# Moving the in-place add of two raw weight blocks from the Pool engine to an accumulating DMA, with the weight-sum semaphores renumbered

A Trainium2 kernel in raw Bass, reviewed for correctness before it was run.

## The reference

~~~python
import math
import jax, jax.numpy as jnp
from jax import lax
import numpy as np
D_MODEL = 1024
BATCH = 1
SEQ = 512
DEPTH = 2
DEC_BATCH = 8
DEC_SEQ = 16
PAST_LEN = 128
CHUNK = 64
N_EVEN = (DEPTH + 1) // 2
N_ODD = DEPTH // 2
N_HEADS = 8
N_KV_HEADS = 2
Q_PER_KV = N_HEADS // N_KV_HEADS
HEAD_DIM = 64
ATTN_WIDTH = N_HEADS * HEAD_DIM
KV_WIDTH = N_KV_HEADS * HEAD_DIM
WINDOW = 128
WINDOW_CHUNKS = WINDOW // CHUNK
N_BUCKETS = 32
MAX_DISTANCE = 128
CONV_WIDTH = D_MODEL // 2
CONV_K = 3
IN_WIDTH = ATTN_WIDTH + 2 * KV_WIDTH + 3 * CONV_WIDTH
MIX_WIDTH = ATTN_WIDTH + CONV_WIDTH
SPLIT_POINTS = (ATTN_WIDTH, ATTN_WIDTH + KV_WIDTH, ATTN_WIDTH + 2 * KV_WIDTH,
                ATTN_WIDTH + 2 * KV_WIDTH + CONV_WIDTH, ATTN_WIDTH + 2 * KV_WIDTH + 2 * CONV_WIDTH)
POOL_SIZES = (2, 4, 8, 16)
POOL_GROUPS = len(POOL_SIZES)
POOL_GROUP = D_MODEL // POOL_GROUPS
POOL_MAX = max(POOL_SIZES)
D_FF = 2816
EPS = 1e-6
NEG = -1e30
kernel_name = "hybrid_streaming_encoder_step"
def rms_norm(x, g):
    xf = x.astype(jnp.float32)
    y = xf * lax.rsqrt(jnp.mean(xf * xf, axis=-1, keepdims=True) + EPS)
    return (y * g.astype(jnp.float32)).astype(x.dtype)
def swiglu(h, w_gate, w_up, w_down):
    return (jax.nn.silu(h @ w_gate) * (h @ w_up)) @ w_down
def rel_bucket(rel):
    half = N_BUCKETS // 2
    ret = jnp.where(rel > 0, half, 0)
    n = jnp.abs(rel)
    max_exact = half // 2
    nf = jnp.maximum(n, 1).astype(jnp.float32)
    large = max_exact + (jnp.log(nf / max_exact) / math.log(MAX_DISTANCE / max_exact)
                         * (half - max_exact)).astype(jnp.int32)
    large = jnp.minimum(large, half - 1)
    return ret + jnp.where(n < max_exact, n, large)
def rel_bias(q_pos, k_pos, table):
    b = rel_bucket(k_pos[None, :] - q_pos[:, None])
    bias = jnp.take(table, b, axis=0).astype(jnp.float32)
    return jnp.transpose(bias, (2, 0, 1)).reshape(N_KV_HEADS, Q_PER_KV, q_pos.shape[0], k_pos.shape[0])
def attend(q, k, v, bias, key_valid, sinks):
    s = jnp.einsum('bnqhgd,bnkhd->bnhgqk', q, k).astype(jnp.float32) * (HEAD_DIM ** -0.5) + bias
    if key_valid is not None:
        s = jnp.where(key_valid[None, :, None, None, None, :], s, NEG)
    sink = sinks.astype(jnp.float32).reshape(N_KV_HEADS, Q_PER_KV)[:, :, None, None]
    m = jnp.maximum(jnp.max(s, axis=-1, keepdims=True), sink)
    p = jnp.exp(s - m)
    w = p / (jnp.sum(p, axis=-1, keepdims=True) + jnp.exp(sink - m))
    return jnp.einsum('bnhgqk,bnkhd->bnqhgd', w.astype(v.dtype), v)
def attn_prompt(q, k, v, sinks, table):
    B, S = q.shape[:2]
    nc = S // CHUNK
    kb_len = WINDOW + CHUNK
    qb = q.reshape(B, nc, CHUNK, N_KV_HEADS, Q_PER_KV, HEAD_DIM)
    def band(t):
        tp = jnp.pad(t, ((0, 0), (WINDOW, 0), (0, 0), (0, 0)))
        tp = tp.reshape(B, nc + WINDOW_CHUNKS, CHUNK, N_KV_HEADS, HEAD_DIM)
        return jnp.concatenate([tp[:, j:j + nc] for j in range(WINDOW_CHUNKS + 1)], axis=2)
    offs = jnp.arange(kb_len) - WINDOW
    bias = rel_bias(jnp.arange(CHUNK), offs, table)
    k_pos = jnp.arange(nc)[:, None] * CHUNK + offs[None, :]
    out = attend(qb, band(k), band(v), bias, k_pos >= 0, sinks)
    return out.reshape(B, S, ATTN_WIDTH)
def attn_sample(q, k, v, ck, cv, t0, sinks, table):
    B, T = q.shape[:2]
    kk = jnp.concatenate([ck, k], axis=1)
    vv = jnp.concatenate([cv, v], axis=1)
    q_pos = t0 + jnp.arange(T)
    k_pos = t0 - ck.shape[1] + jnp.arange(kk.shape[1])
    bias = rel_bias(q_pos, k_pos, table)
    out = attend(q[:, None], kk[:, None], vv[:, None], bias, None, sinks)
    return out.reshape(B, T, ATTN_WIDTH)
def short_conv(u, hist, w):
    T = u.shape[1]
    up = jnp.concatenate([hist, u], axis=1)
    y = sum(w[j] * up[:, j:j + T] for j in range(CONV_K))
    return y, up[:, -(CONV_K - 1):]
def pool_mix(h, hist, t0, w_pool, scale):
    B, T, _ = h.shape
    lh = hist.shape[1]
    hp = jnp.concatenate([hist, h], axis=1)
    cs = jnp.pad(jnp.cumsum(hp.astype(jnp.float32), axis=1), ((0, 0), (1, 0), (0, 0)))
    t = jnp.arange(T)
    end = lh + 1 + t
    hf = h.astype(jnp.float32)
    diffs = []
    for g, w in enumerate(POOL_SIZES):
        sl = slice(g * POOL_GROUP, (g + 1) * POOL_GROUP)
        cnt = jnp.minimum(t0 + t + 1, w)
        csg = cs[..., sl]
        mean = (jnp.take(csg, end, axis=1) - jnp.take(csg, end - cnt, axis=1)) / cnt[:, None].astype(jnp.float32)
        diffs.append(mean - hf[..., sl])
    d = jnp.stack(diffs, axis=2).astype(h.dtype)
    y = jnp.einsum('btgc,gce->btge', d, w_pool).reshape(B, T, D_MODEL) * scale
    return y, hp[:, -(POOL_MAX - 1):]
def trunk(x, cache_k, cache_v, cache_conv, cache_pool, t0, norm_g, ffn_w_gate, ffn_w_up, ffn_w_down,
          mix_w_in, mix_w_out, conv_w, attn_sinks, rel_bias_table, pool_w, pool_scale, final_norm_g):
    first = cache_k is None
    B, T = x.shape[:2]
    new_k, new_v, new_conv, new_pool = [], [], [], []
    for layer in range(DEPTH):
        x = x + 0.5 * swiglu(rms_norm(x, norm_g[layer, 0]), ffn_w_gate[layer, 0], ffn_w_up[layer, 0], ffn_w_down[layer, 0])
        h = rms_norm(x, norm_g[layer, 1])
        if layer % 2 == 0:
            e = layer // 2
            q, k, v, bg, cg, xi = jnp.split(h @ mix_w_in[e], SPLIT_POINTS, axis=-1)
            q = q.reshape(B, T, N_KV_HEADS, Q_PER_KV, HEAD_DIM)
            k = k.reshape(B, T, N_KV_HEADS, HEAD_DIM)
            v = v.reshape(B, T, N_KV_HEADS, HEAD_DIM)
            if first:
                a = attn_prompt(q, k, v, attn_sinks[e], rel_bias_table)
                keep = min(WINDOW, T)
                new_k.append(k[:, -keep:])
                new_v.append(v[:, -keep:])
                hist = jnp.zeros((B, CONV_K - 1, CONV_WIDTH), h.dtype)
            else:
                a = attn_sample(q, k, v, cache_k[e], cache_v[e], t0, attn_sinks[e], rel_bias_table)
                new_k.append(k)
                new_v.append(v)
                hist = cache_conv[e]
            c, conv_state = short_conv(cg * xi, hist, conv_w[e])
            new_conv.append(conv_state)
            x = x + jnp.concatenate([a, bg * c], axis=-1) @ mix_w_out[e]
        else:
            o = layer // 2
            hist = jnp.zeros((B, 0, D_MODEL), h.dtype) if first else cache_pool[o]
            p, pool_state = pool_mix(h, hist, t0, pool_w[o], pool_scale[o])
            new_pool.append(pool_state)
            x = x + p
        x = x + 0.5 * swiglu(rms_norm(x, norm_g[layer, 2]), ffn_w_gate[layer, 1], ffn_w_up[layer, 1], ffn_w_down[layer, 1])
    return (rms_norm(x, final_norm_g), jnp.stack(new_k), jnp.stack(new_v), jnp.stack(new_conv), jnp.stack(new_pool))
def setup_inputs(seed: int = 0) -> dict:
    key = jax.random.key(seed)
    ks = jax.random.split(key, 20)
    f32 = jnp.float32
    def nrm(k, shape, s):
        return s * jax.random.normal(k, shape, f32)
    lc = min(WINDOW, PAST_LEN)
    return {
        "x_prompt": nrm(ks[0], (BATCH, SEQ, D_MODEL), 1.0),
        "x_sample": nrm(ks[1], (DEC_BATCH, DEC_SEQ, D_MODEL), 1.0),
        "cache_attn_k": nrm(ks[2], (N_EVEN, DEC_BATCH, lc, N_KV_HEADS, HEAD_DIM), 1.0),
        "cache_attn_v": nrm(ks[3], (N_EVEN, DEC_BATCH, lc, N_KV_HEADS, HEAD_DIM), 1.0),
        "cache_conv": nrm(ks[4], (N_EVEN, DEC_BATCH, CONV_K - 1, CONV_WIDTH), 1.0),
        "cache_pool": nrm(ks[5], (N_ODD, DEC_BATCH, POOL_MAX - 1, D_MODEL), 1.0),
        "norm_g": 1.0 + nrm(ks[6], (DEPTH, 3, D_MODEL), 0.05),
        "ffn_w_gate": nrm(ks[7], (DEPTH, 2, D_MODEL, D_FF), D_MODEL ** -0.5),
        "ffn_w_up": nrm(ks[8], (DEPTH, 2, D_MODEL, D_FF), D_MODEL ** -0.5),
        "ffn_w_down": nrm(ks[9], (DEPTH, 2, D_FF, D_MODEL), D_FF ** -0.5),
        "mix_w_in": nrm(ks[10], (N_EVEN, D_MODEL, IN_WIDTH), D_MODEL ** -0.5),
        "mix_w_out": nrm(ks[11], (N_EVEN, MIX_WIDTH, D_MODEL), MIX_WIDTH ** -0.5),
        "conv_w": nrm(ks[12], (N_EVEN, CONV_K, CONV_WIDTH), CONV_K ** -0.5),
        "attn_sinks": nrm(ks[13], (N_EVEN, N_HEADS), 0.5),
        "rel_bias_table": nrm(ks[14], (N_BUCKETS, N_HEADS), 0.5),
        "pool_w": nrm(ks[15], (N_ODD, POOL_GROUPS, POOL_GROUP, POOL_GROUP), POOL_GROUP ** -0.5),
        "pool_scale": 1.0 + nrm(ks[16], (N_ODD, D_MODEL), 0.1),
        "final_norm_g": 1.0 + nrm(ks[17], (D_MODEL,), 0.05),
    }
def reference(x_prompt, x_sample, cache_attn_k, cache_attn_v, cache_conv, cache_pool, norm_g, ffn_w_gate, ffn_w_up,
              ffn_w_down, mix_w_in, mix_w_out, conv_w, attn_sinks, rel_bias_table, pool_w, pool_scale, final_norm_g):
    y_prompt, k_p, v_p, conv_p, pool_p = trunk(
        x_prompt, None, None, None, None, 0, norm_g, ffn_w_gate, ffn_w_up, ffn_w_down,
        mix_w_in, mix_w_out, conv_w, attn_sinks, rel_bias_table, pool_w, pool_scale, final_norm_g)
    y_sample, k_s, v_s, conv_s, pool_s = trunk(
        x_sample, cache_attn_k, cache_attn_v, cache_conv, cache_pool, PAST_LEN, norm_g, ffn_w_gate, ffn_w_up, ffn_w_down,
        mix_w_in, mix_w_out, conv_w, attn_sinks, rel_bias_table, pool_w, pool_scale, final_norm_g)
    return (y_prompt, y_sample, k_p, v_p, conv_p, pool_p, k_s, v_s, conv_s, pool_s)
_drawn_inputs = setup_inputs
def setup_inputs(seed=0):
    import zlib
    import numpy as np
    out = dict(_drawn_inputs(seed))
    spreads = {}
    factors = {'attn_sinks': 35.656, 'rel_bias_table': 2.917}
    for name, (base, spread) in spreads.items():
        noise = np.random.default_rng([zlib.crc32(name.encode()), seed]).standard_normal(out[name].shape)
        drawn = base * np.exp(spread * noise) if base else spread * noise
        out[name] = __import__('jax').numpy.asarray(drawn.astype(out[name].dtype))
    for name, factor in factors.items():
        out[name] = (out[name] * factor).astype(out[name].dtype)
    return out
~~~

## The kernel before

This version passed the check below.

Parts that the change does not touch are left out, as marked.

~~~python
from contextlib import ExitStack
import numpy as np
import concourse.bass as bass
from concourse import mybir
F32 = mybir.dt.float32
F32R = mybir.dt.float32r
ACT = mybir.ActivationFunctionType
ALU = mybir.AluOpType
AX = mybir.AxisListType
P = 128
D_MODEL, D_FF = 1024, 2816
SEQ, STREAMS, T_NEW = 512, 8, 16
TOKENS = SEQ + STREAMS * T_NEW
HALF = TOKENS // 2
KT = D_MODEL // P
FT = D_FF // P
GROUPS = (4, 6, 6, 6)
PLAIN = GROUPS[0]
FAST = FT - PLAIN
SLOTS = 6
NEXT_TILES = {(0, 3): (0, 0), (1, 3): (0, 1), (2, 3): (1, 0), (3, 1): (1, 1)}
PAIRS = KT // 2
SEVEN = (1, 2)
assert sum(GROUPS) == FT and max(GROUPS) == SLOTS
CHUNK, WINDOW, HD = 64, 128, 64
NCHUNK = SEQ // CHUNK
PAST = 128
EPS = 1e-6
SCALE = HD ** -0.5
POOL_SIZES = (2, 4, 8, 16)
HIST = 15
BAND = 2 * P + 32
NBUCKETS = 32
LINE = 256
CONV_T = 4
IN_CHUNK = {"ffn0": 0, "mix": 30, "ffn1": 39, "ffn2": 69, "pool": 99, "ffn3": 100}
SPLIT_CHUNK = {"ffn0": 0, "mix": 4, "ffn1": 13, "ffn2": 17, "pool": 21, "ffn3": 22}
IN_UNIT = {"ffn0": 0, "mix": 8, "ffn1": 26, "ffn2": 34, "ffn3": 42}
OUT_UNIT = {"ffn0": 0, "mix": 32, "ffn1": 48, "ffn2": 80, "pool": 112, "ffn3": 128}
OUT_CHUNK = {"ffn0": 0, "mix": 16, "ffn1": 24, "ffn2": 40, "ffn3": 56}
OUT_LANDED = {"ffn0": (0, 16), "mix": (128, 48), "ffn1": (320, 16), "ffn2": (448, 16), "ffn3": (576, 16)}
FFN_INDEX = {"ffn0": 0, "ffn1": 1, "ffn2": 2, "ffn3": 3}
NORM = {"ffn0": 0, "mix": 1, "ffn1": 2, "ffn2": 3, "pool": 4, "ffn3": 5, "end": 6}
SPLIT_NORM = {0: 0, 1: 1, 2: 2, 3: 3, 5: 4}
ROWS_NORM = {4: 0, 6: 1}
FFN_PHASE = ("ffn0", "ffn1", "ffn2", "ffn3")
AFTER = {"ffn0": "mix", "mix": "ffn1", "ffn1": "ffn2", "ffn2": "pool", "pool": "ffn3", "ffn3": "end"}
V_REST, V_SCALE, V_CONV, V_ROWS = 48, 56, 64, 76
WARM = (5, 5, 5)
MIX_CHUNKS = [("kv", 0), ("q", 0), ("q", 1), ("conv", 0), ("conv", 1), ("conv", 2), ("conv", 3), ("gate", 0), ("gate", 1)]
PAIRED = [(a, h) for i in range(4) for h in (0, 1) for a in (2 * i, 2 * i + 1)]
HALVES = [(a, h) for h in (0, 1) for a in range(8)]
MIX_UNITS = [(0, 0), (0, 1)] + [(2 * i + 1 + a, h) for i in range(4) for h in (0, 1) for a in (0, 1)]
ATTN_UNITS = NCHUNK + STREAMS // 2
END_TURNS = [(tile, 0, P) for tile in range(5)]
ROW_TURNS = [(0, 0, P), (1, 0, P), (2, 0, P // 2), (2, P // 2, P), (3, 0, P), (4, 0, P)]
ATTN_FROM = 3
DVE_KEEPS = (3, 4, 7)
STEPS = []
# ... lines 60 to 64 left out
N_STEPS = len(STEPS)
CHAIN_BANK = {0: (4, 5), 2: (4, 5), 3: (4, 5), 5: (4, 5), 1: (6, 6), 4: (7, 7), 6: (7, 7)}
# ... lines 67 to 83 left out
PRODUCT_ORDER, FOLD_ORDER = product_order(), fold_order()
PRODUCT_AT = {key: i + 1 for i, key in enumerate(PRODUCT_ORDER)}
FOLD_AT = {key: i + 1 for i, key in enumerate(FOLD_ORDER)}
SPLIT_PART = {0: 1, 1: 1, 4: 2, 5: 2, 2: 3, 3: 3, 6: 4}
# ... lines 88 to 114 left out
def first_half_count(m):
    return 8 if m in (0, 5) else 14
def landed(n):
    return 32 * (n // 2 + 1) + (32 if n >= IN_CHUNK["mix"] + 1 else 0)
def out_order(g, i):
    return ((0, 0), (1, 0), (0, 1), (1, 1)) if i == 0 or (g, i) == (3, 3) else ((0, 0), (0, 1), (1, 0), (1, 1))
LAST_HALVES = [half for i in range(4) for _, half in out_order(3, i)]
def first_k(phase):
    return 8 if phase == "mix" else GROUPS[0]
def wait(eng, sem, value):
    if not isinstance(value, int) or value > 0:
        eng.wait_ge(sem, value)
def bucket_one_hot():
    out = np.zeros((NBUCKETS, LINE), np.float32)
# ... lines 129 to 151 left out
def build(nc, ins, outs):
# ... lines 153 to 157 left out
    line_dram = nc.dram_tensor("bias_lines", (8, CHUNK, LINE), F32, kind="Internal").ap()
    with ExitStack() as stack:
        keep = stack.enter_context
        def sbuf(name, shape, dt=F32):
            return keep(nc.sbuf_tensor(name, shape, dt))
# ... lines 163 to 171 left out
        XG_HI, XG_LO, W_HI, W_LO = (base + 20480 + i for i in (0, 20480, 40960, 57344))
# ... lines 173 to 176 left out
        SS = base + 3 * 20480 + 3 * 16384
# ... lines 178 to 186 left out
        A_HI, A_LO = arena + 24832, arena + 24832 + 20480
        OUT_HI = arena + 68352 + 2560
        OUT_LO = OUT_HI + 8192
# ... lines 190 to 197 left out
        HID_HI, HID_LO = arena + 36864, arena + 52224
# ... lines 199 to 254 left out
        psum = keep(nc.psum_tensor("psum", [P, 8, 512], F32))
        def sem(name):
            return keep(nc.semaphore(name))
        in_landed = [sem(f"in_landed{i}") for i in range(2)]
        out_landed = [sem(f"out_landed{i}") for i in range(2)]
        start_landed = [sem(f"x_landed{i}") for i in range(4)]
# ... lines 261 to 272 left out
        rms_done = sem("rms_done")
        ss_hi_done, ss_lo_done = sem("ss_hi_done"), sem("ss_lo_done")
        squared, totalled, factors_done = sem("squared"), sem("totalled"), sem("factors_done")
        mean_mm, rstd_done, ss_cleared = sem("mean_mm"), sem("rstd_done"), sem("ss_cleared")
        pool_ready, dve_ready, mean_ready = sem("pool_ready"), sem("dve_ready"), sem("mean_ready")
        vec_turned, vec_ready = sem("vec_turned"), sem("vec_ready")
        x_turned, x_ready, x_kept = sem("x_turned"), sem("x_ready"), sem("x_kept")
        second_landed, second_hi_done = sem("second_landed"), sem("second_hi_done")
        line_mm, line_ready = sem("line_mm"), sem("line_ready")
        u_done, tap1_done, tail_kept = sem("u_done"), sem("tap1_done"), sem("tail_kept")
        kv_turned, kv_copied = sem("kv_turned"), sem("kv_copied")
        vs_turned, ck_turned, cconv_turned = sem("vs_turned"), sem("ck_turned"), sem("cconv_turned")
        cache_copied = sem("cache_copied")
        v_cleared = sem("v_cleared")
        u_cleared, tap0_done, conv_done = sem("u_cleared"), sem("tap0_done"), sem("conv_done")
        branch_done, branch_hi, branch_lo = sem("branch_done"), sem("branch_hi"), sem("branch_lo")
        tail_turned, tail_copied = sem("tail_turned"), sem("tail_copied")
        scores_mm, scores_biased, max_done, exp_done = sem("scores_mm"), sem("scores_biased"), sem("max_done"), sem("exp_done")
        max_found, ident_cleared = sem("max_found"), sem("ident_cleared")
        inv_done, probs_done, probs_turned, probs_copied = sem("inv_done"), sem("probs_done"), sem("probs_turned"), sem("probs_copied")
        values_mm, attn_hi, attn_lo = sem("values_mm"), sem("attn_hi"), sem("attn_lo")
        sum_done, fast_hi, fast_split = sem("sum_done"), sem("fast_hi"), sem("fast_split")
        prod_mm, evac_done, gate_done = sem("prod_mm"), sem("evac_done"), sem("gate_done")
        block_made, block_hi, block_lo = sem("block_made"), sem("block_hi"), sem("block_lo")
        upper_done, fold_done, copy_done = sem("upper_done"), sem("fold_done"), sem("copy_done")
        tsum_done, tsum_hi, tsum_lo = sem("tsum_done"), sem("tsum_hi"), sem("tsum_lo")
        band_mm, band_hi, band_lo = sem("band_mm"), sem("band_hi"), sem("band_lo")
        xg_done, row_sums_mm, row_rms_done, row_rstd_done = sem("xg_done"), sem("row_sums_mm"), sem("row_rms_done"), sem("row_rstd_done")
        rows_turned, rows_left, rows_right = sem("rows_turned"), sem("rows_left"), sem("rows_right")
        kv_stored, conv_stored, rows_stored = sem("kv_stored"), sem("conv_stored"), sem("rows_stored")
        def cols(half, lo=0, hi=HALF):
            return slice(half * HALF + lo, half * HALF + hi)
        def turn_bank(i):
            return (4, 5, 2, 3)[i % 4] if i < KT else 4 + i % 2
        def in_bank(phase, u):
            return 2 * (u % 3) if phase == "ffn0" else 2 * (u % 2)
        def out_banks(g, i):
            return 2 if (g, i) == (3, 3) else 4
        def rows_pair(r, i):
            return (0 if i >= 3 else i % 2) if r == 0 else i % 3
        def row_stats(part):
            return [(slice(0, P), slice(0, 2)), (slice(0, 64), slice(2, 3))] if part == 0 else [(slice(0, P), slice(2, 5))]
        def sums_bank(r, part):
# ... lines 316 to 329 left out
            return views
        def conv_views(j, half, tap):
            if half == 0:
                return [(conv_y[:, j, 0:HALF], u_p[:, j % 2, tap:tap + HALF])]
            return [(conv_y[:, j, HALF:SEQ], u_p[:, j % 2, HALF + tap:SEQ + tap]),
                    (conv_y[:, j, SEQ:].rearrange("p (s t) -> p s t", s=STREAMS), u_s[:, j % 2, :, tap:tap + T_NEW])]
        def weight_slots(tensor, lo, hi):
            return tensor[:].rearrange("p j t (h k) c -> p (j t h) (k c)", h=2)[:, lo:hi]
        def raw_blocks(slot, lo, hi):
            return in_raw[:, slot].rearrange("p t (h k) c -> p (t h) (k c)", h=2)[:, lo:hi]
        def chunk_of(index, f):
            return FAST * index + f - PLAIN
        def in_free(eng, n, tile=0):
            old = n - 2
            if old < 0:
                return
            phase = [name for name, first in IN_CHUNK.items() if first <= old][-1]
            f = old - IN_CHUNK[phase]
            if phase in FFN_INDEX and f >= PLAIN:
                s = N_STEPS * FFN_INDEX[phase] + f - PLAIN
                eng.wait_ge(fast_split, 4 * s + 2)
                eng.wait_ge(sum_done, 4 * s + 4 - tile)
            else:
                eng.wait_ge(in_split, 2 * (SPLIT_CHUNK[phase] + f) + 2)
        def split_source(s, part):
            if part in (3, 4):
                return sums[:, 0:2, 0:width_of(s)] if part == 3 else sums[:, 2:3, 0:width_of(s)]
            return step_raw(s, load_number(s))[part - 1]
        def split_target(tensor, s, part):
            slots = tensor[:].rearrange("p j t (h k) c -> p (j t h) (k c)", h=2)
            chosen = {1: slice(0, 2), 2: slice(4, 8, 3) if s % N_STEPS % 2 else slice(4, 6), 3: slice(2, 4), 4: slice(6, 7)}[part]
            return slots[:, chosen, 0:width_of(s)]
        def step_raw(s, n):
            width = width_of(s)
            return [in_raw[:, n % 2, t, 0:2 * width // P].rearrange("p (h k) c -> p h (k c)", h=2) for t in range(2)]
        def width_of(s):
            return 4 * P if STEPS[s % N_STEPS][0] == "in" else 3 * P
        def load_number(s):
            return IN_CHUNK[FFN_PHASE[s // N_STEPS]] + PLAIN + s % N_STEPS
        def hidden_block(slot, k):
            if slot in (2, 3, 5):
                t = {2: 0, 3: 1, 5: 2}[slot]
                return ht_hi[:, t, k], ht_lo[:, t, k]
# ... lines 373 to 388 left out
        PRODUCTS = ["B11", "B21", "T2", "T3", "T1", "T4", "B22"]
        BLOCKS = ["T3", "T2", "B11", "B21", "T1", "T4", "B22"]
# ... lines 391 to 394 left out
        MADE = {"B11": 1, "B21": 2, "B12": 3, "B22": 4, "T3": 5, "T1": 6, "T2": 7, "T4": 8}
        block = keep(nc.Block())
        @block.sync
        def _(sp):
            def load_ffn_in(phase, layer, which, f):
                n = IN_CHUNK[phase] + f
                in_free(sp, n)
                for t, w in enumerate((w_gate, w_up)):
                    sp.dma_start(in_raw[:, n % 2, t],
                                 w[layer, which].rearrange("(k p) c -> p k c", p=P)[:, :, f * P:f * P + P]).then_inc(in_landed[n % 2], 16)
            def load_ffn_out(phase, layer, which, group, d):
                k0, k1 = sum(GROUPS[:group]), sum(GROUPS[:group + 1])
# ... lines 407 to 410 left out
            def load_mix_in(c):
# ... lines 412 to 415 left out
                if kind == "q":
                    for g in range(2):
                        for t in range(2):
                            at = g * 256 + (2 * j + t) * 64
                            sp.dma_start(in_raw[:, slot, t, :, g * 64:g * 64 + 64], wi[:, :, at:at + 64]).then_inc(in_landed[slot], 16)
                    return
                at = {"kv": (512, 640), "conv": (1280 + 128 * j, 1792 + 128 * j), "gate": (768 + 256 * j, 896 + 256 * j)}[kind]
                for t in range(2):
                    sp.dma_start(in_raw[:, slot, t], wi[:, :, at[t]:at[t] + P]).then_inc(in_landed[slot], 16)
            def load_mix_out(d):
                slot = d % 2
# ... lines 427 to 433 left out
            def load_pool():
                n = IN_CHUNK["pool"]
                in_free(sp, n)
                for t in range(2):
                    src = pool_w[0, 2 * t:2 * t + 2].rearrange("g (k p) c -> p (g k) c", p=P)
                    dst = in_raw[:, n % 2, t].rearrange("p (q m) c -> p q (m c)", m=2)
                    sp.dma_start(dst, src).then_inc(in_landed[n % 2], 16)
            def load_step(phase, layer, which, n):
                kind, g, at = STEPS[n]
                number = IN_CHUNK[phase] + PLAIN + n
                for t in (1, 0):
                    in_free(sp, number, t)
                    if kind == "in":
# ... lines 447 to 451 left out
                        src, dst = w[layer, which].rearrange("(k p) c -> p k c", p=P)[:, :, f * P:f * P + P], in_raw[:, number % 2, t]
                        sp.dma_start(dst, src).then_inc(in_landed[number % 2], 16)
                        continue
                    k0, k1 = sum(GROUPS[:g]), sum(GROUPS[:g + 1])
                    columns = slice((2 * at + t) * P, (2 * at + t + 1) * P)
                    src = w_down[layer, which].rearrange("(k p) c -> p k c", p=P)[:, k0:k1, columns]
                    sp.dma_start(in_raw[:, number % 2, t, 0:k1 - k0], src).then_inc(in_landed[number % 2], 16)
            def load_ffn(phase, layer, which, next_in, next_out):
                for f in range(2, PLAIN):
# ... lines 461 to 493 left out
            for b in range(2):
                sp.dma_start(in_raw[:, 1, 1, 4 * b:4 * b + 4],
                             w_up[0, 0].rearrange("(k p) c -> p k c", p=P)[:, 4 * b:4 * b + 4, P:2 * P]).then_inc(in_landed[1], 16)
            for tile, lo in ((2, 64), (3, 0), (4, 0)):
                load_x(tile, (lo, P), (0, D_MODEL), 3)
# ... lines 499 to 523 left out
        def _(pe):
# ... lines 525 to 680 left out
            def fold_product(index, n, slot):
# ... lines 682 to 686 left out
                def hidden_ready(k):
                    if q == 0 and slot in (2, 3, 5):
                        pe.wait_ge(tsum_lo, sums_at(index, g, k, {2: 0, 3: 1, 5: 2}[slot]))
                    elif q == 0:
                        i, half = {0: (2 * k, 0), 4: (2 * k, 1), 1: (2 * k + 1, 0), 6: (2 * k + 1, 1)}[slot]
                        pe.wait_ge(hidden_lo, low_at(index, g, i, half))
# ... lines 693 to 941 left out
        def _(act):
# ... lines 943 to 974 left out
            def first_hi(t, b):
                act.activation(in_hi[:, 0, t, 4 * b:4 * b + 4], in_raw[:, 0, t, 4 * b:4 * b + 4], ACT.Copy).then_inc(in_hi_done if b else first_hi_done, 1)
            def second_hi(t, b):
                act.activation(in_hi[:, 1, t, 4 * b:4 * b + 4], in_raw[:, 1, t, 4 * b:4 * b + 4], ACT.Copy).then_inc(in_hi_done if b else second_hi_done, 1)
            def in_hi_tile(slot, t):
                act.activation(in_hi[:, slot, t], in_raw[:, slot, t], ACT.Copy).then_inc(in_hi_done, 1)
            def in_hi_split(n):
                act.wait_ge(in_landed[n % 2], landed(n))
                in_hi_tile(n % 2, 0)
                in_hi_tile(n % 2, 1)
            def out_hi_split(to, d, value, k, used):
                act.wait_ge(out_landed[d % 2], value)
                wait(act, out_mm, used)
                act.activation(to[:, d % 2, 0:k], out_raw[:, d % 2, 0:k], ACT.Copy).then_inc(out_hi_done, 1)
            def fast_high(s, part):
                n = load_number(s)
                act.wait_ge(in_landed[n % 2], landed(n))
                if s % N_STEPS:
                    act.wait_ge(prod_mm, max(product_at(s - 1, slot) for slot in {1: (0, 1), 2: (4,), 3: (2, 3), 4: (6,)}[part]))
                if part == 2 and s % N_STEPS > 1:
                    act.wait_ge(prod_mm, product_at(s - 2, 5))
                if part > 1:
                    act.wait_ge(sum_done, 4 * s + {2: 1, 3: 3, 4: 4}[part])
                act.activation(split_target(in_hi, s, part), split_source(s, part), ACT.Copy).then_inc(fast_hi, 1)
            def block_split(name):
                hi, _, made = block_parts[name]
                act.activation(hi[:], made[:], ACT.Copy).then_inc(block_hi, 1)
            def toward_norm(m, p, d, half, v):
                act.wait_ge(x_updated, v + 1)
                wait(act, ss_done, 16 * (m - 1) + p - 1)
                act.activation(sq(p % 2), x[:, d, cols(half)], ACT.Square).then_inc(sq_done, 1)
                if m in SPLIT_NORM:
                    act.activation(xg_hi[:, d, cols(half)], x[:, d, cols(half)], ACT.Copy,
                                   scale=vec[:, bass.ds(8 * m + d, 1)]).then_inc(xg_hi_done, 1)
            def start_high(i):
                half, d = i // 8, i % 8
                act.wait_ge(x_turned, i + 1)
                act.activation(xg_hi[:, d, cols(half)], psum[:, turn_bank(i), 0:HALF], ACT.Copy, scale=vec[:, d:d + 1]).then_inc(xg_hi_done, 1)
            def start_copy(i):
                half, d = i // 8, i % 8
                wait(act, xg_lo_done, i + 1)
                act.activation(x[:, d, cols(half)], psum[:, turn_bank(i), 0:HALF], ACT.Copy).then_inc(x_ready, 1)
            def start_tile(i):
                half, d = i // 8, i % 8
# ... lines 1019 to 1021 left out
            def blocks_between(index, phase, i, q):
                if (i, q) == (0, 3):
                    act.wait_ge(in_mm, IN_UNIT[phase] + 8)
                    block_split("B11")
                    block_split("B21")
                elif (i, q) == (1, 1):
                    block_split("T1")
                elif (i, q) == (1, 3):
                    act.wait_ge(block_lo, 7 * index + BLOCKS.index("T1") + 1)
                    block_split("T4")
                elif (i, q) == (2, 1):
                    block_split("B22")
                elif (i, q) == (2, 3):
                    fast_high(N_STEPS * index, 1)
                    fast_high(N_STEPS * index, 2)
                elif (i, q) == (3, 1):
                    fast_high(N_STEPS * index, 3)
                elif (i, q) == (3, 3):
                    fast_high(N_STEPS * index, 4)
            def gate_high(fast):
# ... lines 1042 to 1046 left out
            def copy(s, fast, slot):
                act.wait_ge(prod_mm, product_at(s, slot))
                if slot == 2:
                    act.wait_ge(evac_done, read_at(fast, "low gate"))
                elif fast:
                    act.wait_ge(evac_done, read_at(fast - 1, {0: "high gate", 4: "high up"}[slot]))
                act.activation(second_copy if slot == 4 else first_copy, psum[:, chain_bank(s, slot), 0:HALF], ACT.Copy).then_inc(copy_done, 1)
# ... lines 1054 to 1119 left out
            def ffn(phase, index):
# ... lines 1121 to 1146 left out
                for g, gk in enumerate(GROUPS):
# ... lines 1148 to 1160 left out
                    for i in range(4):
                        v = OUT_UNIT[phase] + 16 * out_base(g) + 4 * i
                        for q in range(4):
# ... lines 1164 to 1169 left out
                            if half:
                                if i == 3 and g == 3:
                                    if after not in ("mix", "end"):
                                        nxt = "ffn3" if after == "pool" else after
                                        out_hi_split(f_out_hi, j, OUT_LANDED[nxt][0] + OUT_LANDED[nxt][1], first_k(nxt), v + q + 1)
                                elif i < 3:
                                    out_hi_split(f_out_hi, j, landed0 + per * (4 * out_base(g) + i + 2), gk, v + q + 1)
                            if g == 3:
# ... lines 1178 to 1180 left out
                            if g == 3 and after != "end" and (i, q) in NEXT_TILES:
# ... lines 1182 to 1185 left out
                                n = IN_CHUNK[after] + slot
                                act.wait_ge(in_landed[n % 2], landed(n))
                                in_hi_tile(n % 2, t)
            act.dma_start(norm_nat[:, :], norm_g.rearrange("l n (k c) -> (l n k) c", c=P)).then_inc(norm_landed, 16)
            for b in range(2):
                for t, w in enumerate((w_gate, w_up)):
                    act.dma_start(in_raw[:, 0, t, 4 * b:4 * b + 4],
                                  w[0, 0].rearrange("(k p) c -> p k c", p=P)[:, 4 * b:4 * b + 4, 0:P]).then_inc(in_landed[0] if b else first_landed, 16)
            act.wait_ge(dve_ready, 1)
            act.activation(row_rstd[:, 7:8], eps[:, 0:1], ACT.Sqrt)
# ... lines 1196 to 1204 left out
            start_copy(1)
            act.wait_ge(in_landed[0], landed(0))
            first_hi(0, 1)
            start_tile(2)
# ... lines 1209 to 1218 left out
            start_high(7)
            act.wait_ge(in_landed[1], landed(1))
            second_hi(1, 0)
            second_hi(1, 1)
# ... lines 1223 to 1290 left out
            for step, (c, half) in enumerate(MIX_UNITS):
# ... lines 1292 to 1311 left out
                if step == 2:
# ... lines 1313 to 1318 left out
                    act.activation(v_both[0:64, 3:7, 0:64], second[0:64, :, 0:64], ACT.Copy)
                    act.activation(kv_rows[:, 3], second[:, 3], ACT.Copy).then_inc(kv_copied, 1)
                    act.wait_ge(kv_turned, 2)
                    act.activation(v_both[0:64, 7, 0:64], psum[0:64, 4, 384 + 0:384 + 64], ACT.Copy)
# ... lines 1323 to 1373 left out
        def _(dve):
# ... lines 1375 to 1396 left out
            def toward_norm(m, p, d, half, v=None):
# ... lines 1398 to 1400 left out
                if m == NORM["ffn1"]:
                    wait(dve, sq_done, 16 * (m - 1) + p + 1)
                    wait(dve, ss_done, 16 * (m - 1) + p)
                    dve.wait_ge(ss_cleared, 2 * m)
                    dve.tensor_tensor(ss[:, half], ss[:, half], sq(p % 2), ALU.add).then_inc(ss_done, 1)
                if m in SPLIT_NORM:
                    sm = SPLIT_NORM[m]
# ... lines 1408 to 1445 left out
            def update_x(v, d, half, bank, scale):
                wait(dve, out_mm, v + 1)
                dve.scalar_tensor_tensor(x[:, d, cols(half)], psum[:, bank, 0:HALF], scale, x[:, d, cols(half)],
                                         ALU.mult, ALU.add).then_inc(x_updated, 1)
            def ss_low(m):
                for half in range(2):
# ... lines 1452 to 1470 left out
            def gate_low(s, fast):
                dve.wait_ge(prod_mm, product_at(s, 1))
                dve.wait_ge(copy_done, copy_at(fast, 0))
                dve.tensor_tensor(gates[fast % 2][:, :], psum[:, chain_bank(s, 1), 0:HALF], first_copy, ALU.add).then_inc(evac_done, 1)
            def gate_high(s, fast):
                dve.wait_ge(prod_mm, product_at(s, 6))
                dve.wait_ge(copy_done, copy_at(fast, 2))
                dve.tensor_tensor(high_gate, psum[:, chain_bank(s, 6), 0:HALF], first_copy, ALU.add).then_inc(evac_done, 1)
            def up_high(s, fast, g, i):
                dve.wait_ge(prod_mm, product_at(s, 3))
                dve.wait_ge(copy_done, copy_at(fast, 4))
                dve.tensor_tensor(upper_of(g, i), psum[:, chain_bank(s, 3), 0:HALF], second_copy, ALU.add).then_inc(evac_done, 1)
            def hidden_high(index, g, i):
                fast = chunk_of(index, sum(GROUPS[:g]) + i)
# ... lines 1485 to 1515 left out
            def fold(index, g, q, slot):
# ... lines 1517 to 1520 left out
                to = x[:, 2 * q + t, cols(half)]
                dve.scalar_tensor_tensor(to, psum[:, chain_bank(step_of(index, g, GROUPS[g] + q), slot), 0:HALF], 0.5, to, ALU.mult, ALU.add).then_inc(fold_done, 1)
            def in_step(index, g, i):
                s, fast = step_of(index, g, i), chunk_of(index, sum(GROUPS[:g]) + i)
# ... lines 1525 to 1604 left out
            def ffn(phase, index):
# ... lines 1606 to 1611 left out
                for pair in range(PLAIN // 2):
                    for q in range(4):
# ... lines 1614 to 1638 left out
                        if pair == 0:
# ... lines 1640 to 1644 left out
                            normalised(index, m, *((b11_f, "B11", 0, 0), (b21_f, "B21", 1, 0), (b12_f, "B12", 0, 1), (b22_f, "B22", 1, 1))[q])
                        elif q == 1:
                            block_split(index, "T3")
                        elif q == 3:
                            dve.wait_ge(block_made, 8 * index + MADE["T4"])
                            block_split(index, "T2")
                def blocks_between(i, q):
                    if (i, q) == (0, 3):
                        block_split(index, "B11")
                        block_split(index, "B21")
                    elif (i, q) == (1, 1):
                        block_split(index, "T1")
                    elif (i, q) == (1, 3):
                        block_split(index, "T4")
                    elif (i, q) == (2, 1):
                        block_split(index, "B22")
                    elif (i, q) == (2, 3):
                        fast_low(N_STEPS * index, 1)
                        fast_low(N_STEPS * index, 2)
                    elif (i, q) == (3, 1):
                        fast_low(N_STEPS * index, 3)
                    elif (i, q) == (3, 3):
                        fast_low(N_STEPS * index, 4)
                for g, gk in enumerate(GROUPS):
# ... lines 1669 to 1688 left out
                    for i in range(4):
                        v = OUT_UNIT[phase] + 16 * out_base(g) + 4 * i
                        for q, (b, half) in enumerate(out_order(g, i)):
# ... lines 1692 to 1697 left out
                            if half:
                                if i == 3 and g == 3:
                                    if after not in ("mix", "end"):
                                        nxt = "ffn3" if after == "pool" else after
                                        out_lo_split(f_out_hi, f_out_lo, b, OUT_CHUNK[nxt] + b, first_k(nxt))
                                elif i < 3:
                                    out_lo_split(f_out_hi, f_out_lo, b, OUT_CHUNK[phase] + 8 * out_base(g) + 2 * i + 2 + b, gk)
                            if g == 3:
# ... lines 1706 to 1747 left out
            def bias_scores(t):
                dve.wait_ge(scores_mm, t + 1)
                n = keys(t)
                if t < NCHUNK:
                    dve.tensor_copy(probs[:, :, :, 0:1], sink_p[:])
                    for kv in range(2):
                        last = dve.scalar_tensor_tensor(probs[:, kv, :, 1:1 + n],
                                                        psum[:, 4 + kv, 0:384].rearrange("p (a k) -> p a k", a=2)[:, :, 0:n], SCALE,
                                                        bias_p[:, kv, :, WINDOW + CHUNK - n:], ALU.mult, ALU.add)
                    rows = probs[:, :, :, 0:1 + n]
                    negmax, width = stats[:, 0, 0:4].rearrange("p (a b) -> p a b", a=2), 4
                else:
                    for i in range(2):
                        dve.tensor_copy(probs[:, 0, i, 0:1], sink_s[:])
                    for i in range(2):
                        last = dve.scalar_tensor_tensor(probs[:, 0, i, 1:1 + n], psum[:, 4, 192 * i:192 * i + n], SCALE,
                                                        bias_s[:, :], ALU.mult, ALU.add)
                    rows = probs[:, 0, :, 0:1 + n]
                    negmax, width = stats[:, 0, 0:2], 2
                last.then_inc(scores_biased, 1)
                dve.wait_ge(scores_biased, t + 1)
                dve.tensor_reduce(negmax, rows, AX.X, ALU.max).then_inc(max_found, 1)
                dve.wait_ge(max_found, t + 1)
                dve.tensor_scalar(stats[:, 0, 0:width], stats[:, 0, 0:width], -1.0, None, ALU.mult).then_inc(max_done, 1)
            def scaled_probs(t):
                n = keys(t)
                width = 4 if t < NCHUNK else 2
                dve.wait_ge(exp_done, 4 * (t + 1))
                dve.reciprocal(stats[:, 2, 0:width], stats[:, 1, 0:width]).then_inc(inv_done, 1)
                dve.wait_ge(inv_done, t + 1)
                for q in range(width):
                    row = probs[:, q // 2, q % 2, 1:1 + n]
                    if t < NCHUNK:
# ... lines 1781 to 1813 left out
            for step, (c, half) in enumerate(MIX_UNITS):
# ... lines 1815 to 1840 left out
                if kind == "conv":
# ... lines 1842 to 1860 left out
                    for tap, done in ((1, tap1_done), (2, conv_done)):
                        if tap == 2:
                            dve.wait_ge(tap1_done, conv)
                        for dst, src in conv_views(j, half, tap):
                            row = V_CONV + CONV_T * tap + j
                            last = dve.scalar_tensor_tensor(dst, src, vec[:, row:row + 1], dst, ALU.mult, ALU.add)
                        last.then_inc(done, 1)
                    if half:
# ... lines 1869 to 1925 left out
            rows_out(1, 1)
            row_factor(1, 1)
            for turn in (2, 3, 4):
                rows_out(1, turn)
        @block.gpsimd
        def _(pool):
            def less(index, made, a, b, newest):
                pool.wait_ge(block_made, 8 * index + MADE[newest])
                for k in range(4):
                    last = pool.tensor_tensor(made[:, k], a[:, k], b[:, k], ALU.subtract)
                last.then_inc(block_made, 1)
            def squares_sum(m, halves):
                for p, half in enumerate(halves):
                    pool.wait_ge(sq_done, 16 * (m - 1) + p + 1)
                    wait(pool, ss_done, 16 * (m - 1) + p)
                    pool.wait_ge(ss_cleared, 2 * m)
                    pool.tensor_tensor(ss[:, half], ss[:, half], sq(p % 2), ALU.add).then_inc(ss_done, 1)
            def weight_sum(to, a, b, op, width):
                for part in (slice(0, width // 2), slice(width // 2, width)):
                    last = pool.tensor_tensor(to[:, part], a[:, part], b[:, part], op)
                last.then_inc(sum_done, 1)
            def block_and_weight_sums(phase, index):
                if index == 3:
                    pool.wait_ge(rows_stored, 16 * 9)
                less(index, mix_f[1], b22_f, b12_f, "B22")
                less(index, b12_f, b12_f, b11_f, "T3")
                less(index, mix_f[0], b22_f, b12_f, "T1")
                less(index, mix_f[2], b21_f, mix_f[0], "T2")
                for i in range(N_STEPS):
                    s = N_STEPS * index + i
                    n, width = load_number(s), width_of(s)
                    own = step_raw(s, n)
                    raw = [own[t][:, h] for t in range(2) for h in range(2)]
                    pool.wait_ge(in_landed[n % 2], landed(n))
                    weight_sum(raw[2], raw[2], raw[3], ALU.add, width)
                    if i == 0:
                        pool.wait_ge(block_lo, 7 * index + BLOCKS.index("B21") + 1)
                    if s:
                        pool.wait_ge(fast_split, 4 * (s - 1) + 3)
                    pool.wait_ge(sum_done, 4 * s + 1)
                    weight_sum(sums[:, 0], raw[2], raw[0], ALU.subtract, width)
                    pool.wait_ge(sum_done, 4 * s + 2)
                    weight_sum(sums[:, 1], raw[3], sums[:, 0], ALU.subtract, width)
                    if s:
                        pool.wait_ge(fast_split, 4 * (s - 1) + 4)
                    weight_sum(sums[:, 2], raw[1], sums[:, 0], ALU.subtract, width)
            pool.memset(ident[:], 0.0).then_inc(ident_cleared, 1)
            pool.wait_ge(ident_cleared, 1)
            pool.affine_select(out=ident[:], in_=ident[:], compare_op=ALU.not_equal, fill=1.0, base=0,
                               pattern=[[-1, P]], channel_multiplier=1).then_inc(pool_ready, 1)
            pool.dma_start(table[:, :], bias_table).then_inc(const_landed, 16)
            pool.dma_start(one_hot[:, :], one_hot_dram).then_inc(const_landed, 16)
            pool.dma_start(rest_nat[0:8, :], final_g.rearrange("(k c) -> k c", c=P)).then_inc(vec_landed, 16)
            pool.dma_start(rest_nat[8:16, :], pool_scale[0].rearrange("(k c) -> k c", c=P)).then_inc(vec_landed, 16)
            pool.dma_start(rest_nat[16:28, :], conv_w[0].rearrange("w (k c) -> (w k) c", c=P)).then_inc(vec_landed, 16)
            pool.wait_ge(line_ready, 1)
            pool.dma_start(line_dram, line[:, None, :].to_broadcast([8, CHUNK, LINE])).then_inc(line_stored, 16)
            for h in range(8):
                kv, pair, g = h // 4, h // 2 % 2, h % 2
                pool.dma_start(sink_s[h * T_NEW:(h + 1) * T_NEW, :],
                               bass.AP(sinks.tensor, h, [[0, T_NEW], [1, 1]])).then_inc(bias_landed, 16)
                pool.dma_start(sink_p[g * 64:g * 64 + 64, kv, pair, :],
                               bass.AP(sinks.tensor, h, [[0, CHUNK], [1, 1]])).then_inc(bias_landed, 16)
            pool.wait_ge(line_stored, 16)
            block_and_weight_sums("ffn0", 0)
# ... lines 1991 to 2028 left out
INPUTS = ["x_prompt", "x_sample", "cache_attn_k", "cache_attn_v", "cache_conv", "cache_pool", "norm_g", "ffn_w_gate",
          "ffn_w_up", "ffn_w_down", "mix_w_in", "mix_w_out", "conv_w", "attn_sinks", "rel_bias_table", "pool_w",
          "pool_scale", "final_norm_g"]
OUTPUTS = [(1, SEQ, D_MODEL), (STREAMS, T_NEW, D_MODEL), (1, 1, WINDOW, 2, HD), (1, 1, WINDOW, 2, HD), (1, 1, 2, 512),
           (1, 1, HIST, D_MODEL), (1, STREAMS, T_NEW, 2, HD), (1, STREAMS, T_NEW, 2, HD), (1, STREAMS, 2, 512),
           (1, STREAMS, HIST, D_MODEL)]
def kernel(**inputs):
# ... lines 2036 to 2039 left out
    for name in INPUTS:
        a = np.ascontiguousarray(inputs[name])
        arrays[f"in_{name}"] = a
        ins.append(nc.dram_tensor(f"in_{name}", a.shape, mybir.dt.from_np(a.dtype), kind="ExternalInput").ap())
    for i, shape in enumerate(OUTPUTS):
        outs.append(nc.dram_tensor(f"out_{i}", shape, F32, kind="ExternalOutput").ap())
# ... lines 2046 to 2049 left out
~~~

## The change

Each fast step forms four combinations of raw weight blocks on the Pool engine. The first, `raw[2] += raw[3]`, becomes a DMA issued from the Pool queue with `accum_op=ALU.add`, so Pool executes three sums per step instead of four. The DMA for step s+1 is issued between the second and third sums of step s, to hide its latency behind compute. A new semaphore, `blocks_added`, counts 16 per step, and `sum_done` falls from four to three per step.

~~~diff
--- before.py
+++ after.py
@@ -290,8 +290,9 @@
         scores_mm, scores_biased, max_done, exp_done = sem("scores_mm"), sem("scores_biased"), sem("max_done"), sem("exp_done")
         max_found, ident_cleared = sem("max_found"), sem("ident_cleared")
         inv_done, probs_done, probs_turned, probs_copied = sem("inv_done"), sem("probs_done"), sem("probs_turned"), sem("probs_copied")
         values_mm, attn_hi, attn_lo = sem("values_mm"), sem("attn_hi"), sem("attn_lo")
+        blocks_added = sem("blocks_added")
         sum_done, fast_hi, fast_split = sem("sum_done"), sem("fast_hi"), sem("fast_split")
         prod_mm, evac_done, gate_done = sem("prod_mm"), sem("evac_done"), sem("gate_done")
         block_made, block_hi, block_lo = sem("block_made"), sem("block_hi"), sem("block_lo")
         upper_done, fold_done, copy_done = sem("upper_done"), sem("fold_done"), sem("copy_done")
@@ -347,9 +348,9 @@
             f = old - IN_CHUNK[phase]
             if phase in FFN_INDEX and f >= PLAIN:
                 s = N_STEPS * FFN_INDEX[phase] + f - PLAIN
                 eng.wait_ge(fast_split, 4 * s + 2)
-                eng.wait_ge(sum_done, 4 * s + 4 - tile)
+                eng.wait_ge(sum_done, 3 * s + 3 - tile)
             else:
                 eng.wait_ge(in_split, 2 * (SPLIT_CHUNK[phase] + f) + 2)
         def split_source(s, part):
             if part in (3, 4):
@@ -992,10 +993,12 @@
                 if s % N_STEPS:
                     act.wait_ge(prod_mm, max(product_at(s - 1, slot) for slot in {1: (0, 1), 2: (4,), 3: (2, 3), 4: (6,)}[part]))
                 if part == 2 and s % N_STEPS > 1:
                     act.wait_ge(prod_mm, product_at(s - 2, 5))
-                if part > 1:
-                    act.wait_ge(sum_done, 4 * s + {2: 1, 3: 3, 4: 4}[part])
+                if part == 2:
+                    act.wait_ge(blocks_added, 16 * (s + 1))
+                elif part > 2:
+                    act.wait_ge(sum_done, 3 * s + part - 1)
                 act.activation(split_target(in_hi, s, part), split_source(s, part), ACT.Copy).then_inc(fast_hi, 1)
             def block_split(name):
                 hi, _, made = block_parts[name]
                 act.activation(hi[:], made[:], ACT.Copy).then_inc(block_hi, 1)
@@ -1943,30 +1946,36 @@
             def weight_sum(to, a, b, op, width):
                 for part in (slice(0, width // 2), slice(width // 2, width)):
                     last = pool.tensor_tensor(to[:, part], a[:, part], b[:, part], op)
                 last.then_inc(sum_done, 1)
+            def add_in_place(s):
+                n = load_number(s)
+                second = step_raw(s, n)[1]
+                pool.wait_ge(in_landed[n % 2], landed(n))
+                pool.dma_start(second[:, 0], second[:, 1], accum_op=ALU.add).then_inc(blocks_added, 16)
             def block_and_weight_sums(phase, index):
                 if index == 3:
                     pool.wait_ge(rows_stored, 16 * 9)
                 less(index, mix_f[1], b22_f, b12_f, "B22")
                 less(index, b12_f, b12_f, b11_f, "T3")
                 less(index, mix_f[0], b22_f, b12_f, "T1")
                 less(index, mix_f[2], b21_f, mix_f[0], "T2")
+                add_in_place(N_STEPS * index)
                 for i in range(N_STEPS):
                     s = N_STEPS * index + i
                     n, width = load_number(s), width_of(s)
                     own = step_raw(s, n)
                     raw = [own[t][:, h] for t in range(2) for h in range(2)]
-                    pool.wait_ge(in_landed[n % 2], landed(n))
-                    weight_sum(raw[2], raw[2], raw[3], ALU.add, width)
                     if i == 0:
                         pool.wait_ge(block_lo, 7 * index + BLOCKS.index("B21") + 1)
                     if s:
                         pool.wait_ge(fast_split, 4 * (s - 1) + 3)
-                    pool.wait_ge(sum_done, 4 * s + 1)
+                    pool.wait_ge(blocks_added, 16 * (s + 1))
                     weight_sum(sums[:, 0], raw[2], raw[0], ALU.subtract, width)
-                    pool.wait_ge(sum_done, 4 * s + 2)
+                    pool.wait_ge(sum_done, 3 * s + 1)
                     weight_sum(sums[:, 1], raw[3], sums[:, 0], ALU.subtract, width)
+                    if i + 1 < N_STEPS:
+                        add_in_place(s + 1)
                     if s:
                         pool.wait_ge(fast_split, 4 * (s - 1) + 4)
                     weight_sum(sums[:, 2], raw[1], sums[:, 0], ALU.subtract, width)
             pool.memset(ident[:], 0.0).then_inc(ident_cleared, 1)
~~~

## The check

The check is the build for the chip, then a run in the instruction-level simulator with its race detector on. The run must end, and the outputs must be finite and agree with the reference within bounds. The ways it can end:

A. it passes
B. a data race: two accesses to the same memory (SBUF, PSUM or DRAM) that nothing orders, a PSUM bank conflict among them
C. a semaphore race: a wait that different increments can meet, or an increment or clear that is not ordered with a wait and can change what the wait sees
D. deadlock or hang: instructions wait on each other for ever, whether the build finds the cycle, the simulator stops, or the run times out
E. NaN or inf turns up in an output or on the way
F. wrong values: finite, but they differ from the reference by more than the check allows
G. a read of memory that was never written or still holds another tile's data, or an access out of bounds
H. the build refuses the kernel: no space, an operand or instruction that the hardware rules do not allow, or a check of the builder such as low-precision accumulation
I. the chip stops the program with an error

## The review, before the run

**`sum_done` counts.** `weight_sum` now runs three times per step: `sums[:, 0]` gives 3s+1, `sums[:, 1]` gives 3s+2 and `sums[:, 2]` gives 3s+3.
- ACT waits `3 * s + part - 1`, which is 3s+2 for part 3 (it reads `sums[:, 0:2]`) and 3s+3 for part 4. Correct.
- `in_free` waits `3 * s + 3 - tile`. Tile 1 (`raw[2]`, `raw[3]`) is free after `sums[:, 1]`, and tile 0 after `sums[:, 2]`. Correct.
- Pool waits 3s+1 before `sums[:, 1]` reads `sums[:, 0]`. Correct.
- No other use of `sum_done` is visible. A stale one in the omitted lines would hang, since the total is now 312 over 104 steps.

**`blocks_added` counts.** There is one DMA per step: one before the loop, then 25 under `if i + 1 < N_STEPS`, making 26 per phase. Step s finishes at 16(s+1), which is what Pool and ACT part 2 wait for. Pool waits for the full count of s before issuing s+1, so one DMA is in flight and partial increments cannot mix.

**The accumulating DMA.** `second[:, 0]` and `second[:, 1]` are disjoint [128, 512] or [128, 384] contiguous views. The Trainium skill (DMA: Bandwidth & Descriptors) allows accumulation only on the Pool queue, and that is the queue used. `in_raw` appears to be fp32, because SP loads it without a cast, so the sum is the same fp32 add.

**`in_raw` ordering.**
- Load before DMA: `pool.wait_ge(in_landed[n % 2], landed(n))` requires both tiles.
- DMA before readers: ACT part 2 waits on `blocks_added`, and Pool waits on it before `sums[:, 0]`. The DVE low half presumably follows `fast_hi`, as before.
- Readers before reload: `in_free` needs `fast_split` 4s+2 and `sum_done` 3s+2. Both come after the DMA completes.
- `raw[0]` and `raw[1]` stay covered by the same `in_landed` wait, now made one step earlier.

**Deadlock.** Pool now waits for load s+1 before it issues `sums[:, 2]` of step s. That load reuses the slot of step s-1 and needs `fast_split` 4(s-1)+2 and `sum_done` up to 3s.
- Pool already waited `fast_split` 4(s-1)+3 before `sums[:, 0]` of step s, and `sum_done` 3s+1 before `sums[:, 1]`. Both gates are therefore open.
- The remaining risk is an omitted SP item, queued before load s+1, that needs part 4 of step s. The group 0 out loads finish their splits earlier, and group 3 loads past the first pair belong after the steps.
- The last step of a phase issues no early DMA, so nothing crosses phases.

**`sums` reuse, the least trusted place.** `sums[:, 2]` of step s-1 reads `sums[:, 0]`. Then `sums[:, 0]` of step s overwrites it on the same engine.
- The old wait on `sum_done` 4s+1 happened to prove the earlier read complete. The new `blocks_added` wait does not, because its DMA was issued before that read. `fast_split` 4(s-1)+3 does not either, since part 3 needs only 3(s-1)+2.
- What remains is Pool program order for a write after a read. Both instructions are elementwise over the same partitions. The Trainium skill (GPSIMD Engine Reference) says each core finishes its share of one instruction before the next, and limits the hazard to reads of another core's writes. The hazard is benign by that account.
- A detector that demands a semaphore for every same-engine conflict would report it. The chain `less(index, b12_f, b12_f, b11_f, "T3")` does wait for such a read. A wait on `sum_done` 3s before `sums[:, 0]` would close it.

Other `sums` reuse is safe. `sums[:, 1]` is read only by parts 3, covered by `fast_split` 4(s-1)+3, and `sums[:, 2]` waits 4(s-1)+4.

**Numerics and initialisation.** The values and operands are the same, and both halves are loaded before the add. No new NaN path appears.

Chances: A 0.55, B 0.31, C 0.02, D 0.05, E 0.01, F 0.02, G 0.01, H 0.03, I 0.00.

Forecast: A

## The result

The version failed with a data race.

~~~text
RaceCondition: Single-core race (core 0)
WRITE(sums_61) without proper synchronization with prior op READ(sums_61) which is Pool instruction #52, but this WRITE is only synchronized with Pool instructions through #50.
Prior Instruction I-25871 :  PL TensorTensor out=[dt.float32@sums_61_set+1024:[[1536, 128], [1, 256]]] in=[dt.float32@in_raw_set+512:[[4096, 128], [1, 256]], dt.float32@sums_61_set:[[1536, 128], [1, 256]]] op=AluOpType.subtract 
Current Instruction I-25875 :  PL TensorTensor wait:S[blocks_added]>=32 out=[dt.float32@sums_61_set:[[1536, 128], [1, 256]]] in=[dt.float32@in_raw_set+3072:[[4096, 128], [1, 256]], dt.float32@in_raw_set+2048:[[4096, 128], [1, 256]]] op=AluOpType.subtract 
~~~

## The repair

A later version passed the same check. Against the failing version:

~~~diff
--- before.py
+++ after.py
@@ -1964,18 +1964,19 @@
                     s = N_STEPS * index + i
                     n, width = load_number(s), width_of(s)
                     own = step_raw(s, n)
                     raw = [own[t][:, h] for t in range(2) for h in range(2)]
                     if i == 0:
                         pool.wait_ge(block_lo, 7 * index + BLOCKS.index("B21") + 1)
                     if s:
                         pool.wait_ge(fast_split, 4 * (s - 1) + 3)
                     pool.wait_ge(blocks_added, 16 * (s + 1))
+                    wait(pool, sum_done, 3 * s)
                     weight_sum(sums[:, 0], raw[2], raw[0], ALU.subtract, width)
                     pool.wait_ge(sum_done, 3 * s + 1)
                     weight_sum(sums[:, 1], raw[3], sums[:, 0], ALU.subtract, width)
                     if i + 1 < N_STEPS:
                         add_in_place(s + 1)
                     if s:
                         pool.wait_ge(fast_split, 4 * (s - 1) + 4)
                     weight_sum(sums[:, 2], raw[1], sums[:, 0], ALU.subtract, width)
             pool.memset(ident[:], 0.0).then_inc(ident_cleared, 1)
~~~

## Why

**The fault.** Within a step, Pool computes `sums[:, 0]`, then `sums[:, 1]`, then `sums[:, 2]`. The third reads `sums[:, 0]`: `weight_sum(sums[:, 2], raw[1], sums[:, 0], ALU.subtract, width)`. The next step overwrites that same block: `weight_sum(sums[:, 0], raw[2], raw[0], ALU.subtract, width)`. This is a write after a read on one engine, and after the change no wait orders the two.

**What ordered it before.** Step s began with `weight_sum(raw[2], raw[2], raw[3], ALU.add, width)` on Pool, which raised `sum_done` to 4s+1. `pool.wait_ge(sum_done, 4 * s + 1)` stood before `sums[:, 0]`. That add came after `sums[:, 2]` of step s-1, whose own increment is 4s. Waiting for 4s+1 therefore also waited for the earlier read. The wait was needed for `raw[2]` and ordered the reuse of `sums[:, 0]` as a side effect.

The change moved the add to a DMA and replaced the wait with `pool.wait_ge(blocks_added, 16 * (s + 1))`. The data dependence on `raw[2]` survived, but the side effect did not.

**The trip in the message.** The current instruction waits for `blocks_added` >= 32, and 16(s+1) = 32 gives s = 1. It reads `in_raw` at offsets 3072 and 2048, which are `raw[2]` and `raw[0]` of slot 1. Load number 4 + 1 = 5 uses that slot.

The prior instruction writes `sums` at 1024 and reads `in_raw` at 512 and `sums` at 0. That is the first half (256 of 512 columns) of `sums[:, 2]` in step 0, on slot 0. So step 1 writes `sums[:, 0]` with nothing proving that step 0's last sum has read it. Step 1 is the first trip where this can happen.

**Why the remaining waits do not help.**
- `fast_split` >= 4·0+3 = 3 appears to reach back through ACT part 3 (the lines that raise it are omitted), which needs `sum_done` 3·0+2 = 2. That is the end of `sums[:, 1]`.
- `blocks_added` >= 32 reports a DMA issued by `add_in_place(s + 1)`, before `sums[:, 2]` in program order.

Both stop short of the read. "Through #50" against "#52" fits this if the DMA counts as the Pool instruction between the second half of `sums[:, 1]` and the first half of `sums[:, 2]`. The message does not name #50, so that numbering is an inference.

**The repair.** Its only new line is `wait(pool, sum_done, 3 * s)`, placed before `sums[:, 0]`. The third increment of step s-1 brings `sum_done` to 3(s-1)+3 = 3s, and it sits on the second half of `sums[:, 2]`. At s = 0 the helper `wait` emits nothing. It cannot block for ever, because the increment belongs to an earlier Pool instruction that does not depend on this wait.

The line adds a true completion order between read and write and does not hide them from the check. The accumulating DMA, its early issue, the renumbered `in_free` and the ACT waits are all unchanged in the passing version, so none of them needed repair for this check once the lost order was restored.

**Not settled.** One report is shown. That later trips with i >= 1 would be reported too appears to follow from the printed code but was not run. At i = 0 of a later phase, the `less` chain waits on Pool's own `block_made` increments before the sums, so those trips appear ordered already.

## On a chip

Probably only the checker objects. The Trainium skill (GPSIMD Engine Reference) says that a Pool core starts the next instruction after finishing its share of the previous one, and places the hazard in reads of partitions that a different core wrote; here read and write cover the same 128 partitions elementwise, so each core overwrites only what it has already read itself. That page reports no measurement of a write after a read, and no chip run is shown.

## The review in hindsight

The review found the exact pair of accesses and named it as the least trusted place. It showed why `blocks_added` and `fast_split` both fall short, and it wrote the repair: "A wait on `sum_done` 3s before `sums[:, 0]` would close it." It then forecast A, with B at 0.31.

The step that went wrong is the one from "The hazard is benign by that account." to a forecast of A. The quoted sentence answers what a chip would do, while the check is a run with the race detector on. The review named a detector that would report the pair, but the forecast leaned, without checking, on this detector accepting program order on one engine.

The code held a hint against that, though no proof. `less(index, mix_f[1], b22_f, b12_f, "B22")` reads `b12_f`, and `less(index, b12_f, b12_f, b11_f, "T3")` then overwrites it. By `MADE`, "T3" is count 5, the increment of the first of these two. The second uses nothing that the first produced, so the one hazard that the printed code shows for its wait is a write after a read on Pool.

The review cited that very line and left it as a remark. A passing kernel that pays for such a wait does not show that the detector demands it, but it was a hint, and it should have moved the forecast toward B.

## What to carry to other kernels

When an operation moves from an engine to a DMA, list everything that the removed wait proved, not only the operand it was written for: here the count raised by a later Pool instruction also vouched for Pool's earlier reads. For each buffer reused across trips, find the wait that covers its last reader, including a reader on the same engine. This race detector did not accept Pool program order alone for this write after a read, even though the chip's account suggests no harm. A DMA's completion does not by itself prove that instructions its issuing engine ran after issuing it are complete, and whether it proves anything of earlier ones has to be checked too.
